# A change to a kernel

A Trainium2 kernel in raw Bass. Each change is traced through the code before it is run; then its result is given, and at the end why.

## The inputs

From the reference program:

~~~python
D_MODEL = 1024
BATCH = 1
SEQ = 512
DEPTH = 2
GRID_W = 64
CTX_LEN = 256
D_MIX = D_MODEL
F_GROUPS = 4
F_GROUP_DIM = 64
F_WIDTH = F_GROUPS * F_GROUP_DIM
MLA_HEADS = 8
QK_NOPE_DIM = 64
QK_ROPE_DIM = 32
V_HEAD_DIM = 64
MLA_WIDTH = MLA_HEADS * V_HEAD_DIM
Q_LORA_RANK = 256
KV_LORA_RANK = 128
CONV_WIDTH = D_MIX - F_WIDTH - MLA_WIDTH
CONV_KERNEL = 31
D_IN = F_WIDTH + Q_LORA_RANK + KV_LORA_RANK + QK_ROPE_DIM + 2 * CONV_WIDTH
SPLITS = (F_WIDTH,
          F_WIDTH + Q_LORA_RANK,
          F_WIDTH + Q_LORA_RANK + KV_LORA_RANK,
          F_WIDTH + Q_LORA_RANK + KV_LORA_RANK + QK_ROPE_DIM)
D_FF = 4 * D_MODEL
N_MOD = 6
ROPE_BASE = 10000.0
ROPE_AXIS_DIM = QK_ROPE_DIM // 2
ATTN_SCALE = (QK_NOPE_DIM + QK_ROPE_DIM) ** -0.5
Q_BLOCK = 128
EPS = 1e-6
HEAD_DIM = 64
ROPE_THETA = 10000.0
DIFF_HEADS = 4
DIFF_QK_DIM = HEAD_DIM
DIFF_V_DIM = 2 * HEAD_DIM
GQA_Q_HEADS = 8
GQA_KV_HEADS = 2
GQA_GROUP = GQA_Q_HEADS // GQA_KV_HEADS
SGU_DIM = D_MODEL
CONV_W = 3
def setup_inputs(seed=0):
    out = dict(first_inputs(seed))
    for name, value in second_inputs(seed + 1).items():
        if name != "x":
            out[name + "_2"] = value
    return out
def setup_inputs(seed=0):
    import zlib
    import numpy as np
    out = dict(_drawn_inputs(seed))
    spreads = {}
    factors = {'ctx': 4.949,
     'norm1_g': 4.986,
     'q_norm_g': 8.0,
     'kv_norm_g': 8.0,
     'b_dw': 8.0,
     'conv_ln_g': 6.729,
     'conv_ln_b': 8.0,
     'diff_lq1_2': 2.945,
     'diff_lk1_2': 2.75,
     'diff_lq2_2': 3.609,
     'diff_lk2_2': 3.099,
     'diff_subln_2': 4.478,
     'gqa_q_norm_2': 8.0,
     'gqa_k_norm_2': 8.0,
     'sgu_b_s_2': 2.717,
     'ffn_conv_b_2': 7.018,
     'sgu_v_norm_2': 3.3}
    for name, (base, spread) in spreads.items():
        noise = np.random.default_rng([zlib.crc32(name.encode()), seed]).standard_normal(out[name].shape)
        drawn = base * np.exp(spread * noise) if base else spread * noise
        out[name] = __import__('jax').numpy.asarray(drawn.astype(out[name].dtype))
    for name, factor in factors.items():
        out[name] = (out[name] * factor).astype(out[name].dtype)
    return out
~~~

## The kernel

This version passes the check below. Parts that the changes do not touch are left out, as marked.

~~~python
from contextlib import ExitStack
import numpy as np
import concourse.bass as bass
from concourse import mybir
F32 = mybir.dt.float32
F32R = mybir.dt.float32r
ACT = mybir.ActivationFunctionType
ALU = mybir.AluOpType
AX = mybir.AxisListType
P = 128
D = 1024
KD = D // P
NC_, NX = 256, 512
T = NC_ + NX
CTX, LAT, ALL = (0, NC_), (NC_, T), (0, T)
# ... lines 16 to 18 left out
TAPS = 31
PAD = TAPS // 2
# ... lines 21 to 26 left out
QUARTERS, QK = 4, 8
# ... lines 28 to 35 left out
VEC_SIZES = [("bias", 4 * CH), ("norm1", 16), ("norm2", 16), ("fin1", 8), ("qn", 4), ("kvn", 2),
             ("dw", 4 * TAPS), ("bdw", 4), ("lng", 4), ("lnb", 4), ("mixn", 16), ("ffnn", 16),
# ... lines 38 to 43 left out
NVEC = _at
# ... lines 45 to 53 left out
N_SGU = N_FFN[0] + FFN_TILES
N_FFN.append(N_SGU + SGU_U + SGU_V + OUT_TILES)
N_TILES = N_FFN[1] + FFN_TILES
MOD_TILES = 4 * CH
RAW = 4
# ... lines 59 to 63 left out
MOD_GROUP = 2 * KD
MOD_RING = 2
# ... lines 66 to 69 left out
def two_towers(nc, a):
    ctx = ExitStack()
    with ctx:
# ... lines 73 to 80 left out
        res, _ = at("residual", KD * T)
# ... lines 82 to 84 left out
        hid_lo_f, _ = at("hidden_lo", QK * T, F32R)
        raw, _ = at("w_raw", RAW * 1024)
        whi, _ = at("w_hi", 2 * 1024, F32R)
        wlo, _ = at("w_lo", 2 * 1024, F32R)
        mod_w, _ = at("mod_w", MOD_RING * 1024)
        small_w, _ = at("small_w", 4096)
        vec, _ = at("vectors", NVEC)
        mod, _ = at("modulation", 2 * MOD_TILES)
        cvec, _ = at("conditions", 2 * D)
        dots, _ = at("modulation_dots", 2 * MOD_GROUP)
        coef, _ = at("coefficients", 64)
        ident, _ = at("identity", P)
        ones, _ = at("ones", P)
        halves, _ = at("half_ones", P)
        swap, _ = at("pair_swap", P)
        chan_dft, _ = at("channel_dft", 256)
        rstd, _ = at("rstd", T)
        tmp, _ = at("scratch", 2 * T)
        rope, _ = at("rope", 2 * NX)
        rtmp, o_rtmp = at("rope_scratch", NX)
        tiny, _ = at("tiny", 64)
        rtmp_b = at("product_scratch", 2 * NX, mybir.dt.bfloat16, o_rtmp)[0][:, :]
        cbuf, _ = at("mixer_space", 2 * QK * T, F32, o_c)
        h_f, _ = at("in_hi_space", KD * T, F32, o_hi)
        l_f, _ = at("in_lo_space", KD * T, F32, o_lo)
# ... lines 110 to 259 left out
        def per_layer(names):
            return [{n: sem(f"{n}_{i}") for n in names} for i in (0, 1)]
        m1 = per_layer(["ckv_in", "ckv_sum", "lora_sums", "lora_ready", "v_mm", "v_cp",
                        "ab_mm", "ab_cp", "y_mm", "y_cp", "f_mm", "f_hi", "f_lo",
                        "u_ready", "u_act", "ln", "p_mm", "p_hi", "p_lo"])
        att_names = ["scores", "maxed", "exped", "p_ready", "turned", "ev",
                     "pv", "pv_hi", "pv_lo", "proj", "proj_act", "proj_dve"]
        att = [{n: sem(f"att{i}_{n}") for n in att_names[:9 if i == 2 else None]} for i in range(3)]
# ... lines 268 to 276 left out
        def mla_plan(layer):
            units, rounds = [], 0
            for h in range(HEADS):
                chunks = ([(0, NC_)] if layer == 0 else []) + [(NC_, T), (NC_ + 256, T)]
                for n, (q0, nk) in enumerate(chunks):
                    units.append(dict(h=h, q0=q0, nk=nk, first=n == 0, turn=rounds,
# ... lines 283 to 285 left out
        def pair_plan():
            looks, plain = [], []
            for c in range(2):
                for x in range(0, NX, P):
                    looks.append([dict(kind=kind, tile=c, x=x, at=(qk, qk)) for kind, qk in
                                  (("first", c), ("second", 2 + c))])
            for c in range(4):
                for x in range(0, NX, P):
                    plain.append(dict(kind="plain", tile=c, x=x, at=(4 + c, 4)))
            order = []
            for first, second in looks:
                order += [first, plain.pop(0), second]
            order += plain
            turns = plains = 0
            for d, pr in enumerate(order):
                qt, kt = pr["at"]
                rows = [slice(64 * side, 64 * side + 64) for side in range(2)]
                pr.update(q=[q2[r, qt, pr["x"]:pr["x"] + P] for r in rows], k=[k2[r, kt, :] for r in rows],
                          turn=None, plains=plains, mate=d - 2 if pr["kind"] == "second" else d + 2)
                if pr["kind"] != "first":
                    pr["turn"] = turns
                    turns += 1
                    plains += pr["kind"] == "plain"
            return order
        plans = [mla_plan(0), mla_plan(1)]
        pairs = pair_plan()
        turned_pairs = [pr for pr in pairs if pr["turn"] is not None]
        n_pairs = len(pairs)
        def projections(layer):
            keys = [("k", (0, 512)), ("k", (512, T))]
            queries = [("q", LAT)] + ([("q", CTX)] if layer == 0 else [])
            early = [(h, [x]) for h in range(2) for x in keys]
            seq = early + [(h, [x]) for h in range(2) for x in queries]
            before, behind = {}, {}
            per = len(plans[layer]) // HEADS
            for h in range(2, HEADS):
                at = (h - 1) * per - 2
                if layer == 0:
                    order = [(at, behind, queries[:1]), (at + 1, behind, keys[:1]),
                             (at + 2, behind, keys[1:] + queries[1:])]
                else:
                    order = [(at, behind, queries[:1]), (at + 1, before, keys[1:]),
                             (at + 1, behind, keys[:1])]
                for d, side, group in order:
                    side[d] = len(seq)
                    seq.append((h, group))
            ready = [max(n for n, (h, _) in enumerate(seq) if h == x) + 1 for x in range(HEADS)]
            roped = [min(n for n, (h, g) in enumerate(seq) if h == x and g[0] == ("q", LAT)) + 1
                     for x in range(HEADS)]
            return seq, before, behind, ready, roped
        def place_of(group, i):
            return sum(w(x) for _, x in group[:i])
        LN_FROM = (19, 12)
        TAPS_BEFORE = [dict(queries=0, rope0=11, rope1=12, minimum=14, weigh=15, fourier=21),
                       dict(queries=15, rope0=30, minimum=TAPS, weigh=TAPS, rope1=TAPS, fourier=TAPS)]
        def fourier_out(m, seg):
            return bank(3 + m if seg == LAT else 5 + m, c1=w(seg))
        def early_pieces(layer, slots):
            toks = 6 if layer == 0 else 4
            todo = list(range(toks - 1, 8 if layer == 0 else 6))
            each = -(-len(todo) // slots)
            return [todo[each * i:each * i + each] for i in range(slots)]
        def ln_stages(layer, d):
            segs = [LAT, CTX] if layer == 0 else [LAT]
            return [(g, seg, d - LN_FROM[layer] - 2 * g) for g, seg in enumerate(segs)
                    if 0 <= d - LN_FROM[layer] - 2 * g < 3]
        flat = psum[:, :, :].rearrange("p b c -> p (b c)")
        def p_out(m, seg):
            return bank(3 + 2 * m + (seg == CTX), c1=w(seg))
        def mla_slot(i):
            return tmp2[:, i, :] if i < 2 else small_w[:, 2560:2560 + T] if i == 2 else rstd[:, :]
        def mla_scores(half, nk):
            if nk == T:
                return flat[:, half * T:half * T + T]
            return flat[:, 1024 * half:1024 * half + nk]
        def conv_of(c, seg):
            o = 0 if seg == CTX else NC_ + PAD
            return conv[:, c, o:o + w(seg)]
        def p_slot(i):
            i = i % 6
            return (tmp2[:, i, :] if i < 2 else more_p[:, i - 2, :] if i < 4
                    else cvec[:, D:D + T] if i == 4 else rope[:, 0:T])
        def turned_at(pr, i):
            x = pr["turn"] % 2 * P
            return pair_pt[i // 8][:, i % 8, x:x + P]
        def ffn_marks():
            marks, count = {}, 0
            for layer in (0, 1):
                for part, kk in enumerate(FFN_PARTS):
                    for m in range(8):
                        if (m + 1) * kk % 8:
                            count += 1
                            marks[layer, part, m] = count
            return marks
        marks = ffn_marks()
        block = ctx.enter_context(nc.Block())
        @block.sync
        def _(sp):
            stream, mods = a["stream"], a["mods"]
            def w_load(n, j):
                tile = stream[n:n + 1] if isinstance(n, int) else stream[bass.ds(n, 1)]
                sp.dma_start(raw3[:, j, :], tile.rearrange("a p n -> p (a n)"))\
# ... lines 388 to 424 left out
            sp.dma_start(rope[:, 0:NX], a["rope1"]).then_inc(loaded, 16)
# ... lines 426 to 486 left out
        def _(pool):
# ... lines 488 to 504 left out
            def tap(layer, k):
                x0 = NC_ + PAD if layer else 0
                parts = [(x0, CW)] if layer else [(0, CW // 2), (CW // 2, CW)]
                for a0, a1 in parts:
                    src = u_pad[:, 1, a0 + k:a1 + k]
                    wt = V("dw", (2 * layer + 1) * TAPS + k)
# ... lines 511 to 520 left out
                    if k == TAPS - 1 and a1 == CW:
# ... lines 522 to 527 left out
            for layer in (0, 1):
# ... lines 529 to 533 left out
                for k in range(TAPS):
# ... lines 535 to 537 left out
        def _(act):
# ... lines 539 to 578 left out
            def shifted(cols, shifts, k0=0, k1=KD, between=None):
                segs = both(cols)
                for k in range(k0, k1):
                    act.wait_ge(scaled, 8 * hi_v[0] + k + 1)
                    for (s0, s1), b in segs:
# ... lines 584 to 603 left out
            def parted(v, cols, n, t, shifts):
                first, second = parts(cols)
                if v in PAIRED:
# ... lines 607 to 614 left out
                    square(v, 6, second)
# ... lines 616 to 629 left out
                square(v, 7, second)
# ... lines 631 to 636 left out
            def copy_out(t, dst, cols, func=ACT.Copy):
                segs = both(cols)
                for (s0, s1), b in segs:
# ... lines 640 to 654 left out
            for layer in (0, 1):
# ... lines 656 to 702 left out
                n_units = len(units)
                seq, before, behind, _, _ = projections(layer)
                def proj_ev(n):
                    h, group = seq[n]
                    act.wait_ge(sa["proj"], n + 1)
                    for i, (kind, (x, y)) in enumerate(group):
                        c = place_of(group, i)
                        r = 96 if kind == "q" else 64
                        dst = (qbuf if kind == "q" else kbuf)[0:r, h % 2, x:y]
                        if (kind, (x, y)) == ("q", LAT):
                            if h:
                                act.wait_ge(sa["proj_dve"], h)
                            nc.scalar.activation(rtmp[96:128, :], bank(7, 96, 128), ACT.Copy,
                                                 scale=-MLA_SCALE)
                        last = nc.scalar.activation(dst, bank(7, 0, r, c, c + y - x), ACT.Copy,
                                                    scale=-MLA_SCALE if kind == "q" else 1.0)
                    last.then_inc(sa["proj_act"], 1)
# ... lines 720 to 723 left out
                for i, k in enumerate(toks):
                    act.wait_ge(s["ab_mm"], i + 1)
                    nc.scalar.activation(ab[:, k, :], bank(i % 2), ACT.Copy).then_inc(s["ab_cp"], 1)
                    if i:
                        proj_ev(i - 1)
                def exps(u):
                    un = units[u]
                    act.wait_ge(sa["maxed"], 2 * u + 2)
                    if u >= 2:
                        act.wait_ge(sa["turned"], units[u - 2]["turn"] + units[u - 2]["rounds"])
                    for half in range(2):
                        i = 2 * u + half
                        nc.scalar.activation(mla_slot(i % 4)[:, 0:un["nk"]], mla_scores(half, un["nk"]),
                                             ACT.Exp, bias=tiny[:, 4 + i % 4:5 + i % 4], scale=-1.0,
                                             accum_out=tiny[:, 8 + i % 4:9 + i % 4])\
                          .then_inc(sa["exped"], 1)
                def ev(u):
                    for r in range(units[u]["rounds"]):
                        act.wait_ge(sa["turned"], units[u]["turn"] + r + 1)
                        if u >= 2:
                            act.wait_ge(sa["pv"], u - 1)
                        nc.scalar.activation(pt1[u % 2][:, 4 * r:4 * r + 4, :],
                                             bank(3 + r).rearrange("p (i q) -> p i q", i=4), ACT.Copy)\
                          .then_inc(sa["ev"], 1)
                def pv_hi(u):
                    un = units[u]
                    r0 = 64 * (un["h"] % 2)
                    act.wait_ge(sa["pv"], u + 1)
                    for half in range(2):
                        x = un["q0"] + half * P
                        last = nc.scalar.activation(hi3[r0:r0 + 64, 2 + un["h"] // 2, x:x + P],
                                                    bank(6, 64 * half, 64 * half + 64, 0, P), ACT.Copy)
                    last.then_inc(sa["pv_hi"], 1)
                def act_ln(g, seg, stage):
                    if stage == 0:
                        act.wait_ge(s["ln"], 5 * g + 1)
                        for c in range(2):
                            last = nc.scalar.activation(u_pad[:, c, 0:w(seg)], conv_of(c, seg), ACT.Square)
                        last.then_inc(s["ln"], 1)
                    elif stage == 1:
                        act.wait_ge(s["ln"], 5 * g + 3)
                        inv_sqrt(ckv[:, 0, 0:w(seg)], bank(7, c1=w(seg)), 2 * P).then_inc(s["ln"], 1)
                def conv_silu():
                    segs = [LAT, CTX] if layer == 0 else [LAT]
                    act.wait_ge(s["ln"], 5 * len(segs))
                    for seg in segs:
                        for c in range(2):
                            last = nc.scalar.activation(conv_of(c, seg), conv_of(c, seg), ACT.Silu,
                                                        bias=V("lnb", 2 * layer + c))
                    last.then_inc(s["u_act"], 1)
                    act.preload_act_table_set(ROOTS)
                segs = both(cols)
                pieces = early_pieces(layer, 2 * len(segs))
                for c in range(2):
                    for _ in segs:
                        for n in pieces.pop(0):
                            proj_ev(n)
                    if c:
                        exps(0)
                    act.wait_ge(s["y_mm"], c + 1)
# ... lines 784 to 789 stand in the diff
                        last = nc.scalar.activation(hi3[:, m, seg[0]:seg[1]], fourier_out(m, seg), ACT.Copy)
                    last.then_inc(s["f_hi"], 1)
                for d in range(n_units + 1):
                    if d:
                        ev(d - 1)
                    if d - 1 in behind:
                        proj_ev(behind[d - 1])
                    if d in before:
# ... lines 798 to 804 stand in the diff
                    for x in ln_stages(layer, d):
                        act_ln(*x)
                for m in range(2):
                    act.wait_ge(s["p_mm"], m + 1)
                    for seg, b in both(cols):
                        last = nc.scalar.activation(hi3[:, 6 + m, seg[0]:seg[1]], p_out(m, seg), ACT.Copy)
                    last.then_inc(s["p_hi"], 1)
                n1, t1 = n0 + IN_TILES + OUT_TILES, t0 + IN_TILES + OUT_TILES
                for j in range(OUT_TILES - 2):
                    ahead(n0 + IN_TILES + j)
                    if j:
                        squares(v, cols, t0 + IN_TILES + j - 1, j - 1)
                squares(v, cols, t1 - 3, 5)
                parted(v, cols, n1 - 1, t1 - 1, lambda k, which: M(layer, 3, k, which))
                v += 1
                e0 = 32 * layer
                c0, c1 = cols
                def quarter(i, last_one=False):
                    for j in range(MLP_STEPS if layer or not last_one else MLP_STEPS - 2):
                        if not (last_one and j == MLP_STEPS - 1):
                            ahead(n1 + j, i * MLP_STEPS)
                        if last_one and j > 8:
                            squares(v, cols, t1 + MLP_STEPS * i + j - 1, j - 9)
                            if layer:
                                square_gained(j - 9)
                        if j < 8:
                            t = t1 + j
                            act.wait_ge(tile_done, i * MLP_STEPS + (n1 + j + 1))
                            if j >= 2:
                                act.wait_ge(hid_ready, i * 8 + (e0 + j - 1))
                            for (s0, s1), b in both(cols):
                                last = nc.scalar.activation(tmp2[:, j % 2, s0:s1],
                                                            bank(2 * (t % 2) + b, c1=s1 - s0), ACT.Relu)
                            last.then_inc(relued, 1)
                            act.wait_ge(drained[t % 2], i * 8 + (t // 2 + 1))
                            nc.scalar.activation(hid_hi3[:, j, c0:c1], tmp2[:, j % 2, c0:c1], ACT.Copy)\
                              .then_inc(hid_hi, 1)
                            if last_one and layer:
                                if j == 0:
                                    act.wait_ge(late["context2"], 16)
                                square_ctx(j)
                if layer:
                    g = coef[:, 32:40]
                    chain.mark(nc.scalar.activation(g, V("fin1", 0, KD), ACT.Square))
# ... lines 849 to 978 left out
            for d in range(n_pairs + 2):
# ... lines 980 to 996 left out
                if d + 1 in SUB_AT:
                    h = SUB_AT.index(d + 1)
                    act.wait_ge(sa["pv_hi"], 1 + max(pr["turn"] for pr in turned_pairs
                                                     if pr["kind"] == "second" and pr["tile"] == h // 2))
# ... lines 1001 to 1108 left out
        def _(pe):
# ... lines 1110 to 1266 left out
            for layer in (0, 1):
# ... lines 1268 to 1300 left out
                n_units = len(units)
                seq, before, behind, heads_ready, _ = projections(layer)
                def project(n):
                    h, group = seq[n]
                    if n:
                        pe.wait_ge(sa["proj_act"], n)
                    for i, (kind, (x, y)) in enumerate(group):
                        c = place_of(group, i)
                        if kind == "q":
                            for k in range(2):
                                mm = pe.matmul(bank(7, c0=c, c1=c + y - x), uq[:, h, k, :], cq[:, k, x:y],
                                               start=(k == 0), stop=(k == 1))
                        else:
                            mm = pe.matmul(bank(7, 0, 64, c, c + y - x), uk[:, h, :], ckv[:, 0, x:y],
                                           start=True, stop=True)
                    mm.then_inc(sa["proj"], 1)
                toks = range(0 if layer == 0 else 2, 6)
                pe.wait_ge(drained[0], (t0 + 10) // 2)
                pe.wait_ge(drained[1], (t0 + 10) // 2)
                for i, k in enumerate(toks):
                    if i >= 2:
                        pe.wait_ge(s["ab_cp"], i - 1)
                    for c in range(2):
                        mm = pe.matmul(bank(i % 2, c0=256 * c, c1=256 * c + 256),
                                       zf[:, c, k * P:(k + 1) * P], chan_dft[:, :], start=True, stop=True)
                    mm.then_inc(s["ab_mm"], 1)
                    if i == 1:
                        pe.wait_ge(s["v_cp"], 6)
                    if i:
                        if i == 5:
                            pe.wait_ge(s["lora_ready"], 3)
                        project(i - 1)
                pe.wait_ge(s["v_cp"], 6)
                pe.wait_ge(s["lora_ready"], 3)
                pe.wait_ge(s["ab_cp"], len(toks))
                def scores(u):
                    un = units[u]
                    if u:
                        pe.wait_ge(sa["exped"], 2 * u)
                    if un["first"]:
                        pe.wait_ge(sa["proj_act"], heads_ready[un["h"]])
                        pe.wait_ge(sa["proj_dve"], un["h"] + 1)
                    for half in range(2):
                        q = qbuf[0:96, un["h"] % 2, un["q0"] + half * P:un["q0"] + half * P + P]
                        cuts = (0, 512 if half == 0 else 256, T) if un["nk"] == T else (0, un["nk"])
                        for n, (x, y) in enumerate(zip(cuts, cuts[1:])):
                            mm = pe.matmul(mla_scores(half, un["nk"])[:, x:y], q,
                                           kbuf[0:96, un["h"] % 2, x:y], start=True, stop=True)
                            if half == 1 and n == 0:
                                mm.then_inc(sa["scores"], 1 if un["nk"] == T else 2)
                    if un["nk"] == T:
                        mm.then_inc(sa["scores"], 1)
                segs = both(cols)
# ... lines 1354 to 1361 stand in the diff
                        nk = w(seg) // P
                        for k in range(nk):
                            for part in range(2):
                                mm = pe.matmul(fourier_out(c, seg),
                                               ab[:, first + k, 256 * c + 128 * part:
# ... lines 1367 to 1375 stand in the diff
                            pe.wait_ge(s["y_cp"], c + 1)
                        for seg, _ in segs:
# ... lines 1378 to 1384 stand in the diff
                    for r in range(units[u]["rounds"]):
                        before = [x for x in units[:u] if x["rounds"] > r]
                        if before:
                            pe.wait_ge(sa["ev"], before[-1]["turn"] + r + 1)
                        for i in range(4 * r, 4 * r + 4):
                            k, p = i // 2, mla_slot((2 * u + i % 2) % 4)
                            mm = pe.transpose(bank(3 + r, c0=i % 4 * P, c1=i % 4 * P + P),
                                              p[:, k * P:(k + 1) * P], ident[:, :])
                        mm.then_inc(sa["turned"], 1)
                def pv(u):
                    un = units[u]
                    if u:
                        pe.wait_ge(sa["pv_lo"], u)
                    n = un["nk"] // P
                    for k in range(n):
                        if k % 2 == 0:
                            pe.wait_ge(sa["ev"], un["turn"] + k // 2 + 1)
                        for half in range(2):
                            mm = pe.matmul(bank(6, 64 * half, 64 * half + 64, 0, P),
                                           v1[:, k, 64 * un["h"]:64 * un["h"] + 64],
                                           pt1[u % 2][:, 2 * k + half, :], start=(k == 0), stop=(k == n - 1))
                    mm.then_inc(sa["pv"], 1)
                def pe_ln(g, seg, stage):
                    if stage == 0:
                        if g == 0:
                            pe.wait_ge(sa["proj_act"], len(seq))
                            pe.wait_ge(tapped, layer + 1)
                            pe.wait_ge(s["u_ready"], 1)
                        else:
                            pe.wait_ge(s["ln"], 5 * g - 1)
                        for c in range(2):
                            mm = pe.matmul(bank(7, c1=w(seg)), ones[:, :], conv_of(c, seg),
                                           start=(c == 0), stop=(c == 1))
                        mm.then_inc(s["u_ready"], 1)
                    elif stage == 1:
                        pe.wait_ge(s["ln"], 5 * g + 2)
                        for c in range(2):
                            mm = pe.matmul(bank(7, c1=w(seg)), ones[:, :], u_pad[:, c, 0:w(seg)],
# ... lines 1423 to 1429 stand in the diff
                    if d:
                        pv(d - 1)
                    if d < n_units:
                        turn(d)
                    if d in behind:
                        project(behind[d])
                    for x in ln_stages(layer, d):
                        pe_ln(*x)
                def p_sums():
                    pe.wait_ge(s["u_act"], 1)
                    for m in range(2):
                        for seg, b in both(cols):
                            for c in range(2):
                                mm = pe.matmul(p_out(m, seg), wp[:, m, c, :], conv_of(c, seg),
                                               start=(c == 0), stop=(c == 1))
                        mm.then_inc(s["p_mm"], 1)
                def mixed_ready(k):
                    if k == 2:
                        pe.wait_ge(sa["pv_lo"], n_units * 3 // 4)
                    if k == 5:
                        pe.wait_ge(sa["pv_lo"], n_units)
                        p_sums()
                    if k >= 6:
                        pe.wait_ge(s["p_lo"], k - 5)
                for j in range(OUT_TILES - 2):
                    n = n0 + IN_TILES + j
                    tile(n, n % 4, t0 + IN_TILES + j, cols, in_hi, in_lo,
                         per_k=None if j else mixed_ready)
                n1, t1 = n0 + IN_TILES + OUT_TILES, t0 + IN_TILES + OUT_TILES
                last_outs(n1 - 2, t1 - 2, cols, in_hi, in_lo, v)
                v += 1
                e0 = 32 * layer
                def quarter(i, first=False, last=False):
                    if first:
                        parted_pair(n1, t1, cols, v - 1)
                    for j in range(2 if first else 0, MLP_STEPS - 2 if last else MLP_STEPS):
                        n, t = n1 + j, t1 + j
                        pe.wait_ge(lo_ready, i * MLP_STEPS + (n + 1))
                        pe.wait_ge(drained[t % 2], i * 8 + t // 2)
                        hi_, lo_ = (hi3, lo3) if j < 8 else (hid_hi3, hid_lo3)
                        for k in range(8):
                            if j == 8:
                                pe.wait_ge(hid_ready, i * 8 + (e0 + k + 1))
                            for q, (wt, x) in enumerate(((whi3, hi_), (whi3, lo_), (wlo3, hi_))):
# ... lines 1474 to 1537 left out
            def pair_scores(d):
# ... lines 1539 to 1541 left out
                for b in (0, 1):
                    for side in range(2):
                        mm = pe.matmul(bank(2 * side + b, c1=384), pr["q"][side],
                                       pr["k"][side][:, 384 * b:384 * b + 384], start=True, stop=True)
                        if b:
                            mm.then_inc(sa["scores"], 1)
# ... lines 1548 to 1745 left out
        def _(dve):
            chain = Chain(dve, d_chain)
            def norm(v, cols, gains, shifts, between=None):
                segs = both(cols)
# ... lines 1750 to 1752 left out
                def low(k):
                    dve.wait_ge(norm_hi, 8 * o + k + 1)
                    for (s0, s1), b in segs:
# ... lines 1756 to 1759 left out
                for k in range(KD):
                    if k >= 2:
                        dve.wait_ge(norm_out, 8 * o + k - 1)
                    for (s0, s1), b in segs:
# ... lines 1764 to 1801 left out
            def parted(v, cols, n, t, gains, shifts, block_, chunk, quarter=None):
# ... lines 1803 to 1807 left out
                def second(i):
                    dve.wait_ge(tile_done, n + i)
                    part_residual(t - 1 + i, 6 + i, cols, 1, block_, chunk)
                if cols == LAT:
                    second(0)
                dve.wait_ge(part_added, parts_before(v) + 2)
                settled(t - 3, t - 2)
                part_norm(v, cols, 0, gains, shifts,
                          between=lambda k: second(int(cols == LAT)) if k == 2 else None)
                if cols == ALL:
                    second(1)
# ... lines 1819 to 1906 left out
            for layer in (0, 1):
# ... lines 1908 to 1937 left out
                def tap(k):
# ... lines 1939 to 1942 left out
                    wt = V("dw", 2 * layer * TAPS + k)
# ... lines 1944 to 1947 left out
                    if k == TAPS - 1:
# ... lines 1949 to 1984 left out
                taps(TAPS_BEFORE[layer]["queries"])
# ... lines 1986 to 1993 left out
                n_units = len(units)
                per = n_units // HEADS
# ... lines 1996 to 1999 left out
                    chain.mark(nc.vector.tensor_tensor(q, q, rope3[64:96, 0, :], ALU.mult))
                    chain.mark(nc.vector.tensor_tensor(rtmp[64:96, :], rtmp[96:128, :],
                                                       rope3[96:128, 0, :], ALU.mult))
                    chain.wait()
                    nc.vector.tensor_tensor(q, q, rtmp[64:96, :], ALU.add).then_inc(sa["proj_dve"], 1)
                def minimum(u):
                    for half in range(2):
                        i = 2 * u + half
                        dve.wait_ge(sa["scores"], i + 1)
                        nc.vector.tensor_reduce(tiny[:, 4 + i % 4:5 + i % 4],
                                                mla_scores(half, units[u]["nk"]), AX.X, ALU.min)\
                          .then_inc(sa["maxed"], 1)
                def weigh(u):
                    for i in (2 * u, 2 * u + 1):
                        dve.wait_ge(sa["exped"], i + 1)
                        r = tiny[:, 24 + i % 4:25 + i % 4]
                        chain.mark(nc.vector.reciprocal(r, tiny[:, 8 + i % 4:9 + i % 4]))
                        chain.wait()
                        p = mla_slot(i % 4)[:, 0:units[u]["nk"]]
                        nc.vector.tensor_scalar(p, p, r, None, ALU.mult).then_inc(sa["p_ready"], 1)
                def pv_lo(u):
                    un = units[u]
                    r0 = 64 * (un["h"] % 2)
                    dve.wait_ge(sa["pv_hi"], u + 1)
                    for half in range(2):
                        x = un["q0"] + half * P
                        last = nc.vector.tensor_tensor(
                            lo3[r0:r0 + 64, 2 + un["h"] // 2, x:x + P],
                            bank(6, 64 * half, 64 * half + 64, 0, P),
                            hi3[r0:r0 + 64, 2 + un["h"] // 2, x:x + P].bitcast(F32), ALU.subtract)
                    last.then_inc(sa["pv_lo"], 1)
                def dve_ln(g, seg, stage):
                    if stage == 0:
                        dve.wait_ge(s["u_ready"], g + 2)
                        for c in range(2):
                            last = nc.vector.scalar_tensor_tensor(
                                conv_of(c, seg), bank(7, c1=w(seg)), -1.0 / (2 * P), conv_of(c, seg),
                                ALU.mult, ALU.add)
                        last.then_inc(s["ln"], 1)
                    elif stage == 2:
                        dve.wait_ge(s["ln"], 5 * g + 4)
                        for c in range(2):
                            last = nc.vector.scalar_tensor_tensor(
                                conv_of(c, seg), conv_of(c, seg), V("lng", 2 * layer + c),
                                ckv[:, 0, 0:w(seg)], ALU.mult, ALU.mult)
                        last.then_inc(s["ln"], 1)
                steps = dict(rope0=lambda: rope_q(0), rope1=lambda: rope_q(1),
                             minimum=lambda: minimum(0), weigh=lambda: weigh(0))
                for step, until in TAPS_BEFORE[layer].items():
                    if step in steps:
# ... lines 2050 to 2055 stand in the diff
                    for seg, b in both(cols):
                        last = nc.vector.tensor_tensor(lo3[:, m, seg[0]:seg[1]],
                                                       fourier_out(m, seg),
                                                       hi3[:, m, seg[0]:seg[1]].bitcast(F32),
                                                       ALU.subtract)
                    last.then_inc(s["f_lo"], 1)
                tap_loops = LN_FROM[layer]
                early = TAPS_BEFORE[layer]["fourier"]
                rest = TAPS - early
# ... lines 2065 to 2071 stand in the diff
                    if d < tap_loops:
                        for k in range(rest * d // tap_loops, rest * (d + 1) // tap_loops):
                            tap(early + k)
                    for x in ln_stages(layer, d):
                        dve_ln(*x)
                    if d:
                        pv_lo(d - 1)
                for m in range(2):
                    dve.wait_ge(s["p_hi"], m + 1)
                    for seg, b in both(cols):
                        last = nc.vector.tensor_tensor(lo3[:, 6 + m, seg[0]:seg[1]], p_out(m, seg),
                                                       hi3[:, 6 + m, seg[0]:seg[1]].bitcast(F32),
                                                       ALU.subtract)
                    last.then_inc(s["p_lo"], 1)
                n1, t1 = n0 + IN_TILES + OUT_TILES, t0 + IN_TILES + OUT_TILES
                for j in range(OUT_TILES - 2):
                    if j < 4:
                        for m in range(MOD_OUT[layer] // 4 * j, MOD_OUT[layer] // 4 * (j + 1)):
                            mod_tile(m0 + m, m, True)
                    if j == 4:
                        if MOD_OUT[layer]:
                            mod_out(m0, MOD_OUT[layer], group, True)
                            m0 += MOD_OUT[layer]
                            group += 1
                        gain_table(8, "norm2", 8 * layer, layer, 4, 2)
                    dve.wait_ge(tile_done, n0 + IN_TILES + j + 1)
                    add_residual(t0 + IN_TILES + j, j, cols, layer, 2)
                    if j:
                        add_square(v, j - 1, cols)
                add_square(v, 5, cols)
                parted(v, cols, n1 - 1, t1 - 1, gains_of, lambda k, which: M(layer, 3, k, which), layer, 2)
                v += 1
                if layer:
                    dve.wait_ge(silu_ready, 2)
                e0 = 32 * layer
                per = MOD_QUARTER[layer]
                def quarter(i, last_one=False):
                    half[1] = i * per
                    def low(j):
                        dve.wait_ge(hid_hi, i * 8 + (e0 + j + 1))
                        nc.vector.tensor_tensor(hid_lo3[:, j, c0:c1], tmp2[:, j % 2, c0:c1],
                                                hid_hi3[:, j, c0:c1].bitcast(F32), ALU.subtract)\
                          .then_inc(hid_ready, 1)
                    def mods_out(j):
# ... lines 2116 to 2229 left out
            def pair_max(d):
                for side in range(2):
                    i = 2 * d + side
                    dve.wait_ge(sa["scores"], i + 1)
# ... lines 2234 to 2236 left out
            def pair_weigh(d):
                for i in (2 * d, 2 * d + 1):
# ... lines 2239 to 2243 left out
                    if pairs[d]["kind"] == "second":
# ... lines 2245 to 2351 left out
            def last_residual(v, n, t, layer):
# ... lines 2353 to 2357 left out
                def second():
                    dve.wait_ge(tile_done, n)
                    part_residual(t, 7, LAT, 1, 2 + layer, 5)
                return second
            ffn(0, t3, m0, group)
            t4 = t3 + 2 * FFN_T + 16
            second = last_residual(v, N_SGU, t4 - 1, 0)
            part_norm(v, LAT, 0, gains_of, lambda k, which: M(3, 0, k, which),
                      between=lambda k: second() if k == 1 else None)
# ... lines 2367 to 2413 left out
            second = last_residual(v, N_TILES, t7 - 1, 1)
            for p, seg in enumerate(parts(LAT)):
# ... lines 2416 to 2418 left out
                for k in range(KD):
                    final_norm(k, "fin2", part_of_sum(LAT, p), norm_out, seg)
                    if p == 0 and k == 1:
                        second()
# ... lines 2423 to 2531 left out
def shape_tables():
# ... lines 2533 to 2553 left out
    out = dict(identity=np.eye(P), pair_swap=half, half_ones=np.kron(np.eye(2), np.ones((64, 64))),
               channel_dft=chan, rope1=np.concatenate([cos1, sin1] * 2),
               rope2=np.concatenate([cos2, sin2], 1), dft_x=positions(NX), dft_c=positions(NC_))
    return {k: np.ascontiguousarray(v, dtype=np.float32) for k, v in out.items()}
def layouts(i):
# ... lines 2559 to 2561 left out
    out = dict(
# ... lines 2563 to 2585 left out
~~~

## The check

Each version is built for the chip and then run in the instruction-level simulator with its race detector on. The run must end, and the outputs must be finite and agree with the reference within bounds. A version can fail by a data race, a semaphore race, a deadlock, NaN or inf, wrong values, a read of memory that it has not written, or a refusal by the build. The simulator fills memory that was never written with NaN and refuses most reads of bytes that still belong to an earlier tile. The race detector takes semaphore waits and drains, with what follows from them, as order. Queue order serves between TensorE's matmuls and transposes, except in the row-tile case below; on another engine it does not order a compute instruction's write after an earlier compute instruction's read, whatever the distance. It also counts as data races, when nothing orders them, two engines on one PSUM bank and 32-partition quadrant, reads included; two matmuls from different row tiles of one tiling mode into one bank and quadrant; and two Pool instructions in which different Q7 cores both read or both write the same 16 partitions, the cores being counted from each operand's start partition. A wait on an engine's compute instruction covers its earlier compute instructions. Most reads of SBUF or PSUM bytes last written under another tensor's name are refused, padding included.

## Change 1, to the kernel above

~~~diff
--- before.py
+++ after.py
@@ -784,6 +784,7 @@
                     for seg, _ in segs:
                         last = nc.scalar.activation(yf[:, c, seg[0]:seg[1]], fourier_out(c, seg), ACT.Copy)
                     last.then_inc(s["y_cp"], 1)
+                exps(1)
                 for m in range(2):
                     act.wait_ge(s["f_mm"], m + 1)
                     for seg, _ in segs:
@@ -798,7 +799,7 @@
                         proj_ev(before[d])
                     if d == n_units:
                         conv_silu()
-                    if d + 1 < n_units:
+                    if d and d + 1 < n_units:
                         exps(d + 1)
                     if d:
                         pv_hi(d - 1)
@@ -1354,8 +1355,6 @@
                 pieces = early_pieces(layer, 2 * len(segs))
                 for c in range(2):
                     for seg, _ in segs:
-                        for n in pieces.pop(0):
-                            project(n)
                         if c == 0:
                             pe.wait_ge(late["dft"], 32 * (layer + 1))
                         first, table = (0, dft_c) if seg == CTX else (2, dft_x)
@@ -1367,9 +1366,11 @@
                                                   256 * c + 128 * part + 128],
                                                table[:, part, k, :], start=(k == 0 and part == 0),
                                                stop=(k == nk - 1 and part == 1))
-                    mm.then_inc(s["y_mm"], 1)
-                    if c == 0:
-                        scores(0)
+                        if seg == LAT:
+                            mm.then_inc(s["y_mm"], 1)
+                        for n in pieces.pop(0):
+                            project(n)
+                    scores(c)
                 for m in range(2):
                     for c in range(2):
                         if m == 0:
@@ -1378,7 +1379,7 @@
                             mm = pe.matmul(fourier_out(m, seg), wf[:, m, c, :],
                                            yf[:, c, seg[0]:seg[1]], start=(c == 0), stop=(c == 1))
                     mm.then_inc(s["f_mm"], 1)
-                scores(1)
+                scores(2)
                 pe.wait_ge(s["f_lo"], 2)
                 def turn(u):
                     pe.wait_ge(sa["p_ready"], 2 * u + 2)
@@ -1423,7 +1424,7 @@
                                            start=(c == 0), stop=(c == 1))
                         mm.then_inc(s["ln"], 1)
                 for d in range(n_units + 1):
-                    if d and d + 1 < n_units:
+                    if d > 1 and d + 1 < n_units:
                         scores(d + 1)
                     if d in before:
                         project(before[d])
@@ -2050,6 +2051,7 @@
                         taps(until)
                         steps[step]()
                 taps(TAPS_BEFORE[layer]["fourier"])
+                minimum(1)
                 dve.wait_ge(s["f_mm"], 2)
                 for m in range(2):
                     dve.wait_ge(s["f_hi"], m + 1)
@@ -2065,7 +2067,7 @@
                 for d in range(n_units + 1):
                     if 0 < d < n_units:
                         weigh(d)
-                    if d + 1 < n_units:
+                    if d and d + 1 < n_units:
                         minimum(d + 1)
                     if (d + 1) % per == 0 and 2 <= (d + 1) // per + 1 < HEADS:
                         rope_q((d + 1) // per + 1)
~~~

### Trace

1. The diff, hunk by hunk.
 - ACT: `exps(1)` is added after the `y_cp` copies and before the `f_mm` waits. It reads score banks 0-2 and writes `mla_slot(2)`, `mla_slot(3)` and `tiny`.
 - ACT loop: `exps(d + 1)` is skipped at d=0.
 - PE: `project` moves behind each segment's position transform (bank 7). `y_mm` is incremented when `seg == LAT`. `scores(c)` replaces `scores(0)` alone.
 - PE: `scores(2)` replaces `scores(1)` after the `f_mm` matmuls.
 - PE loop: `scores(d + 1)` starts at d=2.
 - DVE: `minimum(1)` is added before the `f_mm` wait, and the loop's `minimum(d + 1)` starts at d=1.

2. Are all units still served once? PE: 0, 1, 2 up front, then 3 at d=2, up to n_units-1 at d=n_units-2. ACT: 0, 1 up front, 2 at d=1. DVE: 0, 1 up front, 2 at d=1. The last trip is the same for all. Layer 0 has 24 units and layer 1 has 16. The counts agree.

3. Does the moved `project` starve a score? Layer 0: `early_pieces` has toks 6, todo [5,6,7] and 4 slots, giving [5],[6],[7],[]. `heads_ready[0]` is 6, from (0, q CTX) at index 5. PE runs project(5) and project(6) during c=0, before `scores(0)`. ACT runs proj_ev(5) and proj_ev(6) before waiting `y_mm` 1. Layer 1: todo [3,4,5], 2 slots, giving [3,4],[5]. `heads_ready[0]` is 5, from index 4. PE increments `y_mm`, projects 3 and 4, then scores. ACT runs proj_ev(3) and proj_ev(4) first and then finds `y_mm` at 1. No cycle there.

4. Does `if seg == LAT` cover both segments? The order that `both(ALL)` returns is left out. If CTX comes first, the LAT increment follows all matmuls of c, and matmuls complete in program order as the Trainium skill's page on TensorE states. The printed lines do not decide the order, so no verdict rests on it.

5. Does `scores(1)` deadlock? It waits `exped` 2. `exps(0)` on ACT sits in c=1 after the pieces and before the wait for `y_mm` 2, and needs `maxed` 2. `minimum(0)` needs `scores` 2, which `scores(0)` gives. DVE meets rope_q(1) before `minimum(0)` in layer 0; index 6 must be evacuated, and ACT did that in c=0. In layer 1, rope_q(1) comes after `minimum(0)` and `weigh(0)`; proj_ev(5) precedes `exps(0)` on ACT. So `scores(1)` goes ahead.

6. Does `scores(2)` deadlock? It waits `exped` 4, from the new `exps(1)`. That waits `maxed` 4, from the new `minimum(1)`, which waits `scores` 4, from `scores(1)`. None of these waits for `f_mm` or `f_hi`. In layer 1 unit 2 opens head 1 and also waits `proj_act` 6 and `proj_dve` 2, both reached before. `exps(2)` at d=1 waits for `turned` of unit 0, given by turn(0) at d=0. The chain ends.

7. PSUM. For nk=768 the two halves cover flat columns 0-1535, banks 0, 1, 2; for nk=256 they use banks 0 and 2. The transforms use banks 3 to 6 and projections bank 7. Score rewriting is gated by `exped`, and the reader `minimum(u)` finishes before `maxed`, which `exped` follows. Scores, transforms and projections share no bank here.

8. The new early write is to SBUF. For u=1, i is 2 and 3. `mla_slot(2)` is `small_w[:, 2560:2560 + T]`, columns 2560 to 3327; `mla_slot(3)` is `rstd`. Formerly ACT wrote these at d=0, after its waits on `f_mm` 1 and 2. Now they are written before either wait. Which reader does that bypass?

9. What stands in `small_w` (4096 columns)? The views are left out, but the sizes follow from use. `uq[:, h, k, :]` feeds a bank 7 output whose rows 96 to 127 are then read by `bank(7, 96, 128)`, so each tile is 128 wide: 8 * 2 * 128 = 2048. `uk[:, h, :]` gives 64 rows: 8 * 64 = 512. The V weight is 128 by 512: 512. `wf[:, m, c, :]` is 2 * 2 * 128 = 512, and `wp` likewise 512. The sum is 2048 + 512 + 512 + 512 + 512 = 4096, exactly the tensor.

10. `uq` and `uk` are needed until the last head: 2560 columns, exactly where slot 2 starts. `wp` is read in `p_sums` after the whole attention, so it must lie outside 2560-3327, hence at 3584-4095. That leaves the V weight and `wf` in 2560-3583. In either order slot 2 covers columns of `wf`: all 512, or 3072-3327. The V weight is dead by then (`v_cp` 6), but `wf` is not.

11. When is `wf` read? PE issues `pe.matmul(fourier_out(m, seg), wf[:, m, c, :], yf...)` for m=0, 1 after `scores(1)`. It waits only on `y_cp` 1 and 2. ACT issues `y_cp` 2 and then `exps(1)`, which waits only for `maxed` 4, and that comes from `scores(1)`. So PE goes from `scores(1)` to the `wf` matmuls while DVE finishes `minimum(1)` and ACT exponentiates into slot 2.

12. Does anything order the two? The write would need `f_mm`. ACT's first wait on it stands after `exps(1)`. DVE's `dve.wait_ge(s["f_mm"], 2)` stands after `minimum(1)`, so `maxed` carries nothing of it. In the other direction PE's wait for `exped` 4 is in `scores(2)`, behind the matmuls. Both directions are open, in layer 0 and again in layer 1.

13. The other slot: `rstd` was last needed by the earlier norms, whose relevant lines are left out; `lora_ready` 3 was awaited by PE before these scores. No fault can be drawn from it.

14. Weighing: waits and counts close without a cycle, PSUM is disjoint, and the segment order is unprinted. The unordered pair of step 12 is met on any schedule by a detector that follows waits; wrong Fourier outputs would only follow from it. The layout in steps 9 and 10 is inferred from sizes that fill the tensor exactly. The forecast is a data race between ACT's `exps(1)` writing `small_w` and PE's matmuls reading `wf`.

Verdict before the run: it fails with a data race (chance of passing: 17 in 100).

### Result

The version failed with a data race.

~~~text
RaceCondition: Single-core race (core 0)
WRITE(small_w_58) without proper synchronization with prior op READ(small_w_58) which is PE instruction #586, but this WRITE is only synchronized with PE instructions through #584.
Prior Instruction I-5795 :  PE Matmult out=[dt.float32@psum_set+1536:[[4096, 128], [1, 512]]] in=[dt.float32@in_lo_space_77_set+256:[[6144, 128], [1, 512]], dt.float32@small_w_58_set+3072:[[4096, 128], [1, 128]]] start_tensor_calc=True stop_tensor_calc=False tile_size=(128, 128) tile_position=(0, 0) 
Current Instruction I-1794 : ACT Activation wait:S[att0_maxed]>=4 out=[dt.float32@small_w_58_set+2560:[[4096, 128], [1, 768]], dt.float32@tiny_73_set+10:[[64, 128], [1, 1]]] in=[dt.float32@psum_set:[[4096, 128], [1, 768]], dt.float32@tiny_73_set+6:[[64, 128], [1, 1]], -1, 0] func=ActivationFunctionType.Exp  update:S[att0_exped]++1
~~~

## Trying a fix

Steps 8 to 12 found this fault. ACT's I-1794, waiting `att0_maxed` 4, writes `small_w` columns 2560 to 3327 through `mla_slot(2)`; PE's I-5795 reads `wf` from column 3072. The new `exps(1)` needs `f_mm` 2 first, which covers both `wf` passes.

~~~diff
--- before.py
+++ after.py
@@ -785,4 +785,5 @@
                         last = nc.scalar.activation(yf[:, c, seg[0]:seg[1]], fourier_out(c, seg), ACT.Copy)
                     last.then_inc(s["y_cp"], 1)
+                act.wait_ge(s["f_mm"], 2)
                 exps(1)
                 for m in range(2):
~~~

With `f_mm` at 2, every `wf` matmul has completed before slot 2 is written, in both layers. No cycle arises: those matmuls need `scores(1)` and `y_cp` 2, both independent of `exps(1)`, and `scores(2)` comes behind them. No count changes, and `exps(1)` still precedes the `f_hi` copies. The main remaining risk is a second fault hidden by the first, in the moved projections or in the unprinted segment order behind `y_mm`. Passing is likely. Chance of passing: 88 in 100.

The patched version passed the check.

The run confirms that the wait for `f_mm` 2 cures the race and brings no deadlock; it was not run on a chip. `exps(1)` stays ahead of both `f_hi` copies, but can no longer overlap the `wf` matmuls. `f_mm` 1 would likely be enough if `wf` is laid out m before c, which is not printed. The line stands in the layer loop, so it serves layer 1 too.

## Why change 1 failed

The check takes semaphore waits, with what follows from them, as order, and queue order on PE says nothing about ACT. A write by another engine into reused columns therefore needs a wait that follows their last read. The passing kernel had one: `exps(d + 1)` at d=0 came after `act.wait_ge(s["f_mm"], m + 1)` for both m.

The Trainium skill's architecture page says engines run in parallel and unsynchronised access is a real hazard. A chip could feed exponentials into the Fourier output.

The trace in hindsight. The forecast of a data race was right, and by the true cause. Steps 11 and 12 decided it, and they hold.

Steps 9 and 10 inferred the layout of `small_w` from sizes, since the views are left out. The message narrows the choice left open there: a `wf` tile starts at 3072, so the likely overlap is 3072-3327, not all 512 columns. That `wp` starts at 3584 remains an inference.

The report covers layer 0; that the same race stood in layer 1 is read from the code. The patched version passed in both layers, so neither the segment order of step 4 nor the readers of `rstd` in step 13 held a fault that the check finds there.

To carry over. When a step that writes a reused buffer is hoisted above a wait, list what else lives in the overlapped columns and check that a remaining wait covers each last read of it, even if that wait seems to guard another result.
